# A change to a kernel

A Trainium2 kernel in raw Bass. Each change is traced through the code before it is run; then its result is given, and at the end why.

## The inputs

From the reference program:

~~~python
D_MODEL = 1024
BATCH = 1
SEQ = 256
DEPTH = 2
HEAD_DIM = 64
A_HEADS = 8
A_KV_HEADS = 2
B_GROUPS = ((128, 1), (512, 4), (2048, 16))
B_HEADS_PER_GROUP = 4
B_HEADS = len(B_GROUPS) * B_HEADS_PER_GROUP
GRID_W = 64
ROPE_THETA = 10000.0
Q_BLOCK = 128
N_EXPERTS = 16
N_GROUPS = 4
EXPERTS_PER_GROUP = N_EXPERTS // N_GROUPS
TOP_K = 2
D_EXPERT = 256
LN_EPS = 1e-5
RMS_EPS = 1e-6
DN_ALPHA = (2.0 * DEPTH) ** 0.25
DN_BETA = (8.0 * DEPTH) ** -0.25
A_Q = A_HEADS * HEAD_DIM
A_KV = A_KV_HEADS * HEAD_DIM
B_W = B_HEADS * HEAD_DIM
B_OUT = B_HEADS_PER_GROUP * HEAD_DIM
N_IN = A_Q + 2 * A_KV + 3 * B_W + 2 * D_MODEL
IN_SPLITS = (A_Q, A_Q + A_KV, A_Q + 2 * A_KV, A_Q + 2 * A_KV + B_W,
             A_Q + 2 * A_KV + 2 * B_W, A_Q + 2 * A_KV + 3 * B_W)
CHUNK = 64
N_A_LAYERS = max(1, DEPTH // 2)
N_B_LAYERS = DEPTH - N_A_LAYERS
GLA_HEADS = 4
GLA_DK = D_MODEL // 2 // GLA_HEADS
GLA_DV = D_MODEL // GLA_HEADS
GLA_GATE_RANK = 16
GLA_GATE_TAU = 16.0
DIFF_HEADS = 8
def setup_inputs(seed=0):
    out = dict(first_inputs(seed))
    for name, value in second_inputs(seed + 1).items():
        if name != "x":
            out[name + "_2"] = value
    return out
def setup_inputs(seed=0):
    import zlib
    import numpy as np
    out = dict(_drawn_inputs(seed))
    spreads = {}
    factors = {'b_ada': 3.032,
     'q_norm_g': 8.0,
     'k_norm_g': 8.0,
     'a_b_gate_2': 4.058,
     'a_g_norm_2': 7.878,
     'b_lam_k1_2': 2.88,
     'b_lam_q2_2': 64.0,
     'b_lam_k2_2': 200.0,
     'b_g_sub_2': 22.014,
     'moe_b_group_2': 7.162,
     'moe_b_router_2': 8.0}
    for name, (base, spread) in spreads.items():
        noise = np.random.default_rng([zlib.crc32(name.encode()), seed]).standard_normal(out[name].shape)
        drawn = base * np.exp(spread * noise) if base else spread * noise
        out[name] = jnp.asarray(drawn.astype(out[name].dtype))
    for name, factor in factors.items():
        out[name] = (out[name] * factor).astype(out[name].dtype)
    return out
~~~

## The kernel

This version passes the check below. Parts that the changes do not touch are left out, as marked.

~~~python
import math
from contextlib import ExitStack
import numpy as np
import concourse.bass as bass
from concourse import mybir
F32 = mybir.dt.float32
F32R = mybir.dt.float32r
I32 = mybir.dt.int32
ALU = mybir.AluOpType
ACT = mybir.ActivationFunctionType
AX = mybir.AxisListType.X
P = 128
T = 256
TT = T // P
D = 1024
KD = D // P
DEPTH = 2
# ... lines 18 to 28 left out
DDV = 128
BUCKETS, MAX_DIST = 32, 128
ALPHA = (2.0 * DEPTH) ** 0.25
# ... lines 32 to 37 left out
W = 512
SLOT = 4096
RING = 3
ADA_SLOTS = 6 * D // W
IN_SLOTS = 6
GATE_SLOTS = 4
CAP = P // 2
# ... lines 45 to 48 left out
ADA_IN_MIXER = [[(0, n) for n in range(4, 10)] + [(1, n) for n in range(4)] + [(0, 10), (0, 11)],
                [(1, n) for n in range(4, ADA_SLOTS)]]
ADA_BEHIND_IN = [[0, 1, 1, 2, 2, 3, 4], [0, 1, 2, 3, 4]]
ADA_SUMMED_AFTER_IN = [[1, 2, 2, 3, 3, 4, 5], [1, 2, 3, 4, 5]]
ADA_AROUND_ROPE = [((1, 2), (3, 4), (5, 6)), ((1, 2), (3,), (4,))]
ATTENTION_SLOTS = [
    (("ada", 0), ("gate", 0), ("ada", 1), ("gate", 1), ("ada", 2), ("gate", 2), ("ada", 3), ("gate", 3), ("ada", 4)),
    (("ada", 0), ("gate", 0), ("ada", 1), ("gate", 1), ("ada", 2), ("gate", 2), ("gate", 3))]
# ... lines 57 to 62 stand in the diff
    [("ada_first", len(ADA_FIRST))]
    + [(f"{w}{l}", n) for l in range(DEPTH) for w, n in
     (("in", IN_SLOTS + len(ADA_BEHIND_IN[l])), *((f"{what}{i}_", 1) for what, i in ATTENTION_SLOTS[l]),
      ("pa", 1), ("pb", 1), ("out", 2), ("moe", MOE_SLOTS_1))]
    + [("gla_in", 6), ("gla_out", 2), ("moe2", MOE_SLOTS_2), ("v", 1), ("kvq", 1), ("kvq_rest", 3), ("v_rest", 1), ("diff_out", 2), ("moe3", MOE_SLOTS_2)]
):
    SLOTS[_name] = N_SLOTS
    N_SLOTS += _n
CONST = {}
N_CONST = 0
for _name, _n in (("ident", P), ("eps_ln", 1), ("eps_rms", 1), ("one", 1), ("cos", TT * 32), ("sin", TT * 32),
                  ("later", P), ("before", P), ("place", CAP), ("in_chunk", 2), ("visible", 3 * P),
                  ("behind", 16), ("fold", 32), ("bucket", W), ("dist0", TT * T), ("dist1", T), ("dist2", T),
                  ("spare", W)):
    CONST[_name] = (N_CONST, _n)
    N_CONST += _n
VECS = {}
N_VECS = 0
for _name, _n in (("qn0", HD), ("qn1", HD), ("kn0", HD), ("kn1", HD), ("router_bias", NE),
                  ("lq1", HD), ("lk1", HD), ("lq2", HD), ("lk2", HD), ("b_group0", 4),
                  ("b_router0", NE), ("b_group1", 4), ("b_router1", NE)):
    VECS[_name] = (N_VECS, _n)
    N_VECS += _n
N_EARLY_VECS = VECS["b_group0"][0]
COLS = {}
N_COLS = 0
for _name, _n in (("c", KD), ("router", KD * 32), *((f"mix{l}", 2 * KD) for l in range(DEPTH)),
                  *((f"b_ada{l}", 6 * KD) for l in range(DEPTH)), ("route0", KD * 32), ("route1", KD * 32), ("lr", KD * LR), ("g_sub", 1), ("g_norm", KD),
                  *((f"norm{i}", 2 * KD) for i in range(4))):
    COLS[_name] = (N_COLS, _n)
    N_COLS += _n
N_EARLY_COLS = COLS["route0"][0]
ROWS = {}
N_ROWS = 0
for _name, _n in (("ada0", W), ("ada1", W), ("gate2", W), ("b_gate", W), ("rel", DH)):
    ROWS[_name] = (N_ROWS, _n)
    N_ROWS += _n
def in_slot(l, b):
    return SLOTS[f"in{l}"] + b + sum(x < b for x in ADA_BEHIND_IN[l])
def ada_slot(l, i):
    b = ADA_BEHIND_IN[l][i]
    return in_slot(l, b) + 1 + i - ADA_BEHIND_IN[l].index(b)
def ada_index(l, i):
    return len(ADA_BEHIND_IN[l]) + i
def ada_before(l):
    return len(ADA_FIRST) + sum(len(ADA_IN_MIXER[i]) for i in range(l))
# ... lines 109 to 116 left out
    def made(self, sem):
        self.own[sem.name] = self.own.get(sem.name, 0) + 1
        return self.own[sem.name]
# ... lines 120 to 137 left out
def ring_order():
    banks, rounds, last = [], [], [-RING + b for b in range(RING)] + [None] * len(OPEN)
    for s in range(N_SLOTS):
        for b, spans in OPEN.items():
            inside = any(first <= s < end for first, end in spans)
            if inside and last[b] is None:
                last[b] = -N_SLOTS
            elif not inside:
                last[b] = None
        b = min((b for b in range(BANKS) if last[b] is not None), key=lambda i: last[i])
# ... lines 148 to 160 left out
def build(nc, x, consts, vecs, cols, rows, ln_vecs, stream, rel_rows, out):
    with ExitStack() as ctx:
        def sb(name, n, parts=P):
            return ctx.enter_context(nc.sbuf_tensor(name, [parts, n], F32))
        def sb_twin(name, n, parts=P):
            at = -(-nc.sbuf_base // 32) * 32
            return sb(name, n, parts), nc.alloc_sbuf_tensor_at(f"{name}_r", [parts, n], F32R, offset=at)
        def sem(name):
            return ctx.enter_context(nc.semaphore(name))
# ... lines 170 to 185 stand in the diff
        route = sb("route", 24 * TT * NE)
        comb_slot = sb("comb_slot", PAIRS)
        overflow = ctx.enter_context(nc.sbuf_tensor("overflow", [P, 1], I32))
        neg_max, exp_sum = sb("neg_max", 8), sb("exp_sum", 8)
        lam = sb("lam", 8)
        route_w = sb("route_w", KD * 32)
        row_sums = sb("row_sums", 8 * 32)
        token = sb("token", 8)
        scrap = sb("scrap", DEPTH * ADA_SLOTS + 2)
        warm = sb("warm", 24)
        area, area_r = sb_twin("area", 18432)
        ring.extend(area[:, 18432 - (i + 1) * SLOT:18432 - i * SLOT] for i in range(2))
        ring.append(cst[:, CONST["bucket"][0]:CONST["bucket"][0] + SLOT])
        ring.append(area[:, 1792:1792 + SLOT])
        ring.append(early[:, :])
# ... lines 201 to 204 left out
        def const(name):
            o, n = CONST[name]
            return cst[:, o:o + n]
        def vector_(name):
            o, n = VECS[name]
            return vec_early[:, o:o + n] if o < N_EARLY_VECS else vec[:, o - N_EARLY_VECS:o - N_EARLY_VECS + n]
        def col_at(o, n):
            return col_early[:, o:o + n] if o < N_EARLY_COLS else col[:, o - N_EARLY_COLS:o - N_EARLY_COLS + n]
# ... lines 213 to 251 left out
        Y_HI, Y_LO = (area_r[:, 7680 + D * i:7680 + D * (i + 1)].rearrange("p (a n) -> p a n", a=2) for i in range(2))
        PARTS = area[:, 9728:9728 + T]
        COMB = cut(2048, NE, T)
        ALL_GATE, ALL_UP = (mt_sb[:, D * i:D * (i + 1)].rearrange("p (k n) -> p k n", k=KD) for i in range(2))
        ALL_DOWN, ALL_SILU, ALL_ACT = xn_sb[:, 0:1024], xn_sb[:, 1024:1280], xn_sb[:, 1280:1536]
        GK, GV, GR = cut(0, TT, W), cut(1024, TT, D), cut(3072, TT, D)
# ... lines 258 to 263 left out
        QT2, KT2, V2 = cut(0, 2 * 4, T), cut(2048, 2 * 4, T), cut(4096, TT, D)
# ... lines 265 to 273 left out
        work = [ctx.enter_context(nc.psum_tensor(f"work{i}", [P, W], F32)) for i in range(4)]
        acc = [ctx.enter_context(nc.psum_tensor(f"acc{i}", [P, W], F32)) for i in range(4)]
# ... lines 276 to 282 left out
        first_loaded, inputs_loaded, tables_loaded, consts_set = (
            sem(n) for n in ("first_loaded", "inputs_loaded", "tables_loaded", "consts_set"))
        act_chain, dve_chain, pool_chain = sem("act_chain"), sem("dve_chain"), sem("pool_chain")
        ln_loaded, ln_used, rows_loaded = sem("ln_loaded"), sem("ln_used"), sem("rows_loaded")
        ada_ready, ada_used, silu_spread = (sem(n) for n in ("ada_ready", "ada_used", "silu_spread"))
# ... lines 288 to 327 left out
        block = ctx.enter_context(nc.Block())
# ... lines 329 to 333 left out
        def _(sp):
            sp.dma_start(col_early, cols[:, 0:N_EARLY_COLS]).then_inc(first_loaded, 16)
            sp.dma_start(cst[:, 0:N_EARLY], consts[:, 0:N_EARLY]).then_inc(first_loaded, 16)
            sp.dma_start(col[:, :], cols[:, N_EARLY_COLS:N_COLS]).then_inc(first_loaded, 16)
# ... lines 338 to 341 left out
            for s in range(RING, N_SLOTS):
# ... lines 343 to 345 left out
                elif first_of_span(s) and b == RING + 4:
                    sp.wait_ge(k_decayed, 1)
                elif first_of_span(s):
                    sp.wait_ge(acc_filled, 4 * (2 * sum(s >= SLOTS[name] for name in MOE_NAMES) - 1))
                if nth_round(s) > 1:
                    sp.wait_ge(slot_used[b], nth_round(s) - 1)
                sp.dma_start(ring[b][:, :], stream[s, :, :]).then_inc(slot_loaded[b], 16)
            for t in range(TT):
                sp.wait_ge(out_ready, t + 1)
                sp.dma_start(out[t * P:(t + 1) * P, :], X[:, t, :]).then_inc(out_stored, 16)
            sp.wait_ge(out_stored, 16 * TT)
        @block.gpsimd
        def _(pool):
            pool.memset(ones[:, :], 1.0).then_inc(consts_set, 1)
            pool.memset(silu_wide[:, :], 0.0).then_inc(consts_set, 1)
            def load_ln(n):
                if n:
                    pool.wait_ge(ln_used, n)
                pool.dma_start(LNV, bass.AP(ln_vecs.tensor, n * 2 * D, [[0, P], [D, 2], [1, D]]))\
# ... lines 365 to 370 stand in the diff
                .then_inc(tables_loaded, 16)
            pool.dma_start(cst[:, N_EARLY:CONST["spare"][0]], consts[:, N_EARLY:CONST["spare"][0]]).then_inc(tables_loaded, 16)
            load_ln(0)
            n_chain, n_done = [0], [0]
            def ada(l, i):
                s = SLOTS[f"ada{i}_{l}"]
                n = ada_before(l) + ada_index(l, i)
                pool.wait_ge(slot_loaded[RING_BANK[s]], 16 * nth_round(s))
                a = ada_acc[:, (n % 2) * W:(n % 2 + 1) * W]
                w = slot(s)[:, :]
                by_k = w.rearrange("p (k n) -> p k n", k=KD)
                pool.tensor_tensor(by_k, by_k, silu_c[:, :, None].to_broadcast([P, KD, W]), ALU.mult).then_inc(pool_chain, 1)
                for half in (SLOT // 2, SLOT // 4):
                    pool.wait_ge(pool_chain, n_chain[0] + 1)
                    n_chain[0] += 1
                    pool.tensor_tensor(w[:, 0:half], w[:, 0:half], w[:, half:2 * half], ALU.add).then_inc(pool_chain, 1)
                n_chain[0] += 1
                pool.wait_ge(pool_chain, n_chain[0])
                pool.wait_ge(ada_used, n - 1)
                pool.tensor_tensor(a, w[:, 0:W], w[:, W:2 * W], ALU.add).then_inc(ada_by_pool, 1)
                n_done[0] += 1
                pool.wait_ge(ada_by_pool, n_done[0])
                pool.memset(scrap[:, n:n + 1], 0.0).then_inc(slot_used[RING_BANK[s]], 1)
            def low_part(number):
                pool.wait_ge(x_hi_ready, TT * number + 1)
                pool.tensor_tensor(X_LO[:, 0, :], XN[:, 0, :], X_HI[:, 0, :], ALU.subtract).then_inc(x_lo_ready, 1)
            pool.wait_ge(act_chain, 1)
            for l in range(DEPTH):
                for i in range(ADA_BY_DVE[l], len(ADA_IN_MIXER[l]) - len(ADA_BEHIND_IN[l])):
                    ada(l, i)
# ... lines 401 to 420 left out
        def _(pe):
# ... lines 422 to 425 left out
            pe.wait_ge(consts_set, 2)
# ... lines 427 to 430 left out
            def natural(dst, src, w, c0, n, t, last=None, ks=range(KD)):
# ... lines 432 to 435 left out
                if last is not None:
                    ins.then_inc(last, 1)
            def natural_by_parity(dst, w, c0, n, r, last=None):
# ... lines 439 to 441 left out
                if last is not None:
                    ins.then_inc(last, 1)
            def flipped(dst, src, w, c0, last=None, ks=KD, k0=0, n=P):
# ... lines 445 to 447 left out
                if last is not None:
# ... lines 449 to 488 left out
            def release(s):
                if J.j >= 4:
                    pe.wait_ge(bank_drained[(J.j) % 4], nth(J.j - 4))
                pe.matmul(work[J.j % 4][0:1, 0:1], ones[:, 0:1], ones[:, 0:1], start=True, stop=True)\
                    .then_inc(slot_used[RING_BANK[s]], 1)
            def project_out(name, src, ready, sum_rows=False):
                for t in range(TT):
                    for n in range(2):
# ... lines 497 to 503 left out
                        else:
                            natural(acc[2 * n + t][:, :], src, w, 0, W, t, acc_filled)
                            if sum_rows and n == 0:
                                j, bank, filled = begin()
                                pe.wait_ge(rows_split, C.seen(rows_split))
                                pe.matmul(bank[:, 0:4 * 32], ones[:, :], PB[0][:, 1024:1152], start=True, stop=True).then_inc(filled, 1)
# ... lines 510 to 522 left out
            def route_logits(n, ready, between=None):
# ... lines 524 to 528 left out
                if between is not None:
# ... lines 530 to 533 left out
            def moe(number, fc):
# ... lines 535 to 543 left out
                pe.matmul(bank[:, NE:2 * NE], ones[:, :], chosen[:, 0, :], start=False, stop=True)
                pe.matmul(bank[:, 2 * NE:3 * NE], ones[:, :], chosen[:, 0, :], start=True, stop=False)
                pe.matmul(bank[:, 2 * NE:3 * NE], ones[:, :], chosen[:, 1, :], start=False, stop=True).then_inc(counted, 1)
                if number < DEPTH:
                    pe.wait_ge(late_drained, len(ADA_LATE) * (number + 1))
                def gather(double, kk, bank):
                    pe.wait_ge(sel_ready, 4 * number + double + 1)
                    for k in range(2):
                        c = (2 * kk + k) * P
                        for n, (x_part, t) in enumerate((x_part, t) for x_part in (X_HI, X_LO) for t in range(TT)):
# ... lines 554 to 563 left out
                def up(p):
# ... lines 565 to 572 left out
                    for q in range(fc):
# ... lines 574 to 580 left out
                        for kk in range(ks):
# ... lines 582 to 586 left out
                            for half in range(2 * fc * P // W):
                                for e in range(2):
                                    at = (p % 2 * 2 + e) * CAP
                                    ins = pe.matmul(banks[half][e * CAP:(e + 1) * CAP, :], tokens[:, k, at:at + CAP],
                                                    w[:, kk, e, half * W:(half + 1) * W], start=k == 0, stop=k == KD - 1)
                        ins.then_inc(slot_used[RING_BANK[s]], 1)
                def spread_places(b):
                    for i in range(2):
                        for t in range(TT):
                            at = (2 * b + i) * 2 * CAP
                            ins = pe.transpose(work[3][:, i * T + t * P:i * T + (t + 1) * P],
                                               SEL_F[:, t, at:at + 2 * CAP], ident)
# ... lines 599 to 610 left out
                def scatter(p, ns=range(2)):
                    for n in ns:
                        pe.wait_ge(y_lo_ready, 2 * (before_pairs + p) + n + 1)
                        for t in range(TT):
                            for part in (Y_HI, Y_LO):
                                ins = pe.matmul(acc[2 * n + t][:, :], BACK[:, p, t * P:(t + 1) * P], part[:, n, :],
                                                start=p == 0 and part is Y_HI, stop=p == PAIRS - 1 and part is Y_LO)
# ... lines 618 to 648 left out
                def all_tokens():
# ... lines 650 to 671 left out
                    with pe.Fori(0, PAIRS * steps) as i:
                        pe.wait_ge(rest["loaded"], i * (16 * (2 * fc + 1)) + 16 * (2 * fc + 1))
                        for half, w in enumerate((ALL_GATE, ALL_UP)):
# ... lines 675 to 724 left out
                    ins = pe.matmul(bank[g:g + 32, :], silu_wide[:, 32 * k:32 * (k + 1)], w[:, k, :],
                                    start=k < 4, stop=k >= 4)
                ins.then_inc(filled, 1)
                return i
            ada_done = [0]
            def ada_sums(l, n, bank, filled):
# ... lines 731 to 737 stand in the diff
                    for c in range(4):
                        ins = pe.matmul(bank[:, c:c + 1], a[:, c * P:(c + 1) * P], ones[:, 0:1], start=True, stop=True)
                ins.then_inc(filled, 1)
            def ada_finish(l, n, parts):
                pe.wait_ge(fill_drained[parts % 3], parts // 3 + 1)
                i, bank, filled = fill()
                ada_sums(l, n, bank, filled)
            def ada_late(l):
                for i, n in enumerate(ADA_LATE):
                    pe.wait_ge(ada_by_pool, C.seen(ada_by_pool))
                    ada_sums(l, n, LATE_BANKS[i], late_filled)
            def ada_after_in(l, b):
                for (layer, n), at in zip(ADA_IN_MIXER[l], ADA_SUMMED_AFTER_IN[l]):
                    if at != b:
                        continue
                    pe.wait_ge(ada_ready, C.seen(ada_ready))
                    j, bank, filled = begin()
                    ada_sums(layer, n, bank, filled)
            pe.wait_ge(rows_split, C.seen(rows_split))
            pe.matmul(work[0][:, 0:4 * 32], ones[:, :], area[:, 512:640], start=True, stop=True).then_inc(rows_ready, 1)
# ... lines 758 to 771 left out
            for l in range(DEPTH):
# ... lines 773 to 776 left out
                for b in range(IN_SLOTS):
# ... lines 778 to 789 left out
                    elif b == 0:
                        for t in range(TT):
                            one_natural(s, 0, W, t, last_use=t == 1)
                    elif b == 5:
# ... lines 794 to 797 left out
                    elif l and b == 1:
                        two_flipped(s, T, last_use=True)
                    elif b in (1, 4):
# ... lines 801 to 806 left out
                            else:
                                natural_by_parity(bank[:, t * T:(t + 1) * T], w, T, T, t, filled if t else None)
                        if b == 1:
                            two_flipped(s, T, last_use=True)
                        else:
                            release(s)
                    else:
# ... lines 814 to 820 stand in the diff
                    w = weights(s)
                    j, bank, filled = fill()
                    flipped(bank[:, 0:T], HT, w, i % 2 * T)
                    flipped(bank[:, T:2 * T], HT, w, i % 2 * T + P, filled)
                def ada_end(step):
                    if step < ADA_AT_STEP[l]:
                        done = ada_ready if step < ADA_BY_DVE[l] else ada_by_pool
                        pe.wait_ge(done, C.seen(done))
                        i, bank, filled = fill()
                        ada_sums(*ADA_IN_MIXER[l][ada_index(l, step)], bank, filled)
# ... lines 831 to 849 left out
                def values(v, p, first, last, diagonal=False):
                    bank = acc[3]
                    for kt in range(TT):
                        at, n = (kt * P, P) if diagonal else (0, T)
                        for e in range(2):
                            pe.matmul(bank[HD * e:HD * (e + 1), at:at + n], v[e][:, kt, :], p[e][:, kt, :],
                                      start=first and kt == 0, stop=False)
                        for e in range(2):
                            ins = pe.matmul(bank[HD * e:HD * (e + 1), T + at:T + at + n], ones[:, 0:HD], p[e][:, kt, :],
# ... lines 859 to 950 left out
                wb = slot(sbb)[:, 0:2 * D].rearrange("p (k n) -> p k n", k=2)
# ... lines 952 to 969 left out
            pe.matmul(bank[0:DH, :], rows_("rel", BUCKETS), cst[0:BUCKETS, CONST["bucket"][0]:CONST["bucket"][0] + W],
# ... lines 971 to 982 left out
            for t in range(TT):
                j, bank, filled = begin()
                pe.matmul(bank[:, :], LRT[:, t * P:(t + 1) * P], rows_("gate2", LR), start=True, stop=False)
                pe.matmul(bank[:, :], ones[0:1, :], rows_("b_gate", 1), start=False, stop=True).then_inc(filled, 1)
# ... lines 987 to 1104 left out
            def values_diff(p):
                j, bank, filled = begin()
                for e in range(2):
                    h = 2 * p + e
                    for qt in range(TT):
                        for kt in range(qt + 1):
                            o, at = (e * TT + qt) * DDV, (kt + qt) * P
# ... lines 1112 to 1205 left out
        def _(act):
# ... lines 1207 to 1211 left out
            act.wait_ge(consts_set, 2)
# ... lines 1213 to 1227 left out
            def table_for(func):
                at = warms[0]
# ... lines 1230 to 1288 left out
            def moe(number, fc, func, scale, shift):
# ... lines 1290 to 1321 left out
                def all_tokens():
# ... lines 1323 to 1333 left out
                    with act.Fori(0, PAIRS) as i:
                        for step in range(steps):
# ... lines 1336 to 1344 left out
                            act.dma_start(ALL_DOWN, w[:, o:o + D]).then_inc(rest["loaded"], 16)
# ... lines 1346 to 1366 left out
            def ada_out(l, n, bank, drained, count):
                part, half = n // 2, n % 2
                if part % 3 == 2:
                    act.activation(GAIN[:, part // 3, half * W:half * W + T], bank[:, 0:T], ACT.Copy).then_inc(ada_used, 1)
# ... lines 1371 to 1376 left out
                for c in range(4):
                    ins = act.activation(mod_col[:, o + c:o + c + 1], bank[:, c:c + 1], ACT.Identity,
                                         bias=col_at(b + 4 * n + c, 1))
                    if c == 0:
                        ins.then_inc(ada_used, 1)
# ... lines 1382 to 1386 left out
            def ada_after_in(l, b):
                for (layer, n), at in zip(ADA_IN_MIXER[l], ADA_SUMMED_AFTER_IN[l]):
# ... lines 1389 to 1392 left out
                    ada_out(layer, n, work[j % 4], bank_drained[j % 4], nth(j))
# ... lines 1394 to 1547 left out
            def take_o(t):
                act.wait_ge(o_ready, t + 1)
                act.activation(XN[:, t, 0:W], acc[2][:, :], ACT.Copy)
                act.activation(XN[:, t, W:D], acc[3][:, :], ACT.Copy).then_inc(o_taken, 1)
# ... lines 1552 to 1642 left out
        def _(dve):
# ... lines 1644 to 1647 left out
            dve.wait_ge(consts_set, 2)
# ... lines 1649 to 1668 left out
            def normalised(t):
                for n in range(2):
                    part = slice(n * W, (n + 1) * W)
                    dve.tensor_scalar(XN[:, t, part], X[:, t, part], mean_var[:, 2 * t:2 * t + 1], rstd[:, t:t + 1],
                                      ALU.subtract, ALU.mult).then_inc(xn_ready, 1)
                    C.made(xn_ready)
                dve.wait_ge(xn_ready, C.own[xn_ready.name])
            def full_norm(t):
                dve.scalar_tensor_tensor(XN[:, t, :], X[:, t, :], mean_var[:, 2 * t:2 * t + 1], LNV[:, 0, :],
                                         ALU.subtract, ALU.mult).then_inc(dve_chain, 1)
                dve.wait_ge(dve_chain, C.made(dve_chain))
                take_root(t)
                done = ln_used if t else dve_chain
                dve.scalar_tensor_tensor(X[:, t, :], XN[:, t, :], rstd[:, t:t + 1], LNV[:, 1, :],
                                         ALU.mult, ALU.add).then_inc(done, 1)
                dve.wait_ge(done, C.made(done))
            def row_norm(t):
                if t == 0:
                    dve.wait_ge(ln_loaded, C.seen(ln_loaded, 16))
                dve.scalar_tensor_tensor(X[:, t, :], X[:, t, :], mean_var[:, 2 * t:2 * t + 1], LNV[:, 0, :],
                                         ALU.subtract, ALU.mult).then_inc(dve_chain, 1)
                dve.wait_ge(dve_chain, C.made(dve_chain))
                done = ln_used if t else dve_chain
                dve.scalar_tensor_tensor(X[:, t, :], X[:, t, :], rstd[:, t:t + 1], LNV[:, 1, :],
                                         ALU.mult, ALU.add).then_inc(done, 1)
                dve.wait_ge(done, C.made(done))
            def residual_part(b, gain, order, summed=None):
                n, t = b // 2, b % 2
                dve.wait_ge(acc_filled, acc_seen[0] + order.index(b) + 1)
                xs = X[:, t, n * W:(n + 1) * W]
                if gain is None:
                    dve.scalar_tensor_tensor(xs, xs, ALPHA, acc[b][:, :], ALU.mult, ALU.add).then_inc(acc_drained, 1)
                    dve.wait_ge(acc_drained, C.made(acc_drained))
                else:
# ... lines 1703 to 1705 left out
                    done = dve_chain if summed is None else summed
                    dve.scalar_tensor_tensor(xs, xs, ALPHA, tmp, ALU.mult, ALU.add).then_inc(done, 1)
                    dve.wait_ge(done, C.made(done))
# ... lines 1709 to 1767 left out
            def rows_to_route(number, gain):
                two, n = gain is not None, 20 if gain is None else NE
                order = (0, 2, 1, 3)
                first = 0 if two else 4 + 2 * (number - DEPTH)
                for t in range(TT):
# ... lines 1773 to 1784 left out
                    if two:
                        if t == 0:
                            dve.wait_ge(ln_loaded, C.seen(ln_loaded, 16))
                        after(dve.scalar_tensor_tensor(XN[:, t, :], X[:, t, :], m1, LNV[:, 0, :], ALU.subtract, ALU.mult))
# ... lines 1789 to 1792 left out
                        done = ln_used if t else dve_chain
                        dve.scalar_tensor_tensor(X[:, t, :], XN[:, t, :], r1, LNV[:, 1, :], ALU.mult, ALU.add).then_inc(done, 1)
                        dve.wait_ge(done, C.made(done))
# ... lines 1796 to 1798 left out
                        after(dve.scalar_tensor_tensor(term, row(0, n), back, row(2, n), ALU.mult, ALU.add))
                    after(dve.tensor_scalar(drop, m1, -1.0, None, ALU.mult))
                    if two:
                        after(dve.scalar_tensor_tensor(term, row(1, n), drop, term, ALU.mult, ALU.add))
# ... lines 1803 to 1808 left out
                for t in range(TT):
                    term, logits = ROW_TERM[:, t * n:(t + 1) * n], LOGITS[:, t * n:(t + 1) * n]
                    dve.wait_ge(logits_summed, TT * number + t + 1)
                    if two:
                        after(dve.scalar_tensor_tensor(term, work[1 + t][:, 0:n], token[:, t:t + 1], term, ALU.mult, ALU.add))
                    else:
                        after(dve.tensor_tensor(term, work[1 + t][:, 0:n], term, ALU.add))
                    ins = dve.scalar_tensor_tensor(logits, term, rstd[:, t:t + 1], shift, ALU.mult, ALU.add)
                ins.then_inc(logits_made, 1)
                dve.wait_ge(logits_made, C.made(logits_made))
            def low_part(number):
                dve.wait_ge(x_hi_ready, TT * (number + 1))
                dve.tensor_tensor(X_LO[:, 1, :], XN[:, 1, :], X_HI[:, 1, :], ALU.subtract).then_inc(x_lo_ready, 1)
# ... lines 1822 to 1825 left out
            def ranks(dst, src, a):
                lead = route[:, 14 * 32:14 * 32 + a * 16].rearrange("p (a i j) -> p a i j", a=a, i=4)
                behind = const("behind").rearrange("p (i j) -> p i j", i=4)
                dve.tensor_tensor(lead, src[:, :, None, :].to_broadcast([P, a, 4, 4]), src[:, :, :, None].to_broadcast([P, a, 4, 4]),
                                  ALU.subtract).then_inc(dve_chain, 1)
# ... lines 1831 to 1833 left out
                dve.tensor_reduce(dst, lead, AX, ALU.add).then_inc(dve_chain, 1)
# ... lines 1835 to 1844 left out
            def combine(scores, divisor):
# ... lines 1846 to 1849 left out
                dve.tensor_reduce(top, share, AX, ALU.add).then_inc(dve_chain, 1)
                dve.wait_ge(dve_chain, C.made(dve_chain))
                if divisor is not None:
# ... lines 1853 to 1858 left out
            def route_first(l):
# ... lines 1860 to 1863 left out
                dve.tensor_tensor(sel, scores, bias[:, None, :].to_broadcast([P, TT, NE]), ALU.add).then_inc(dve_chain, 1)
# ... lines 1865 to 1869 left out
                dve.tensor_reduce(best.rearrange("p t g -> p (t g)"), by_group(two), AX, ALU.add).then_inc(dve_chain, 1)
# ... lines 1871 to 1877 left out
            def route_second(l):
                logits = LOGITS.rearrange("p (t n) -> p t n", t=TT)
                rank = rt(5)
                dve.tensor_tensor(gl, logits[:, :, 0:4], vector_(f"b_group{l}")[:, None, :].to_broadcast([P, TT, 4]),
                                         ALU.add).then_inc(dve_chain, 1)
                dve.wait_ge(dve_chain, C.made(dve_chain))
                dve.tensor_tensor(el, logits[:, :, 4:20],
                                         vector_(f"b_router{l}")[:, None, :].to_broadcast([P, TT, NE]), ALU.add).then_inc(dve_chain, 1)
# ... lines 1886 to 1888 left out
            def before_exps():
                dve.tensor_reduce(top_g, gl, AX, ALU.max).then_inc(dve_chain, 1)
                dve.wait_ge(dve_chain, C.made(dve_chain))
                dve.tensor_tensor(ex[:, :, 0:4], gl, top_g[:, :, None].to_broadcast([P, TT, 4]), ALU.subtract).then_inc(dve_chain, 1)
# ... lines 1893 to 1895 left out
                for t in range(TT):
                    ins = dve.tensor_tensor(ex[:, t, 4:20].rearrange("p (g e) -> p g e", g=4), el[:, t].rearrange("p (g e) -> p g e", g=4),
                                            top_e[:, t, :, None].to_broadcast([P, 4, 4]), ALU.subtract)
                ins.then_inc(logit_ready, 1)
                C.made(logit_ready)
            def combine_second():
                dve.wait_ge(exp_ready, C.seen(exp_ready))
                dve.tensor_reduce(top_g, ex[:, :, 0:4], AX, ALU.add).then_inc(dve_chain, 1)
                dve.wait_ge(dve_chain, C.made(dve_chain))
                combine(ex[:, :, 4:20], top_g)
            def experts(number, fc, scale, shift, before_combine, combine_now, between=()):
# ... lines 1907 to 1910 left out
                dve.scalar_tensor_tensor(place, work[2][:, 0:TT * NE].rearrange("p (t n) -> p t n", t=TT), 1.0, chosen,
                                         ALU.add, ALU.mult).then_inc(place_ready, 1)
# ... lines 1913 to 1921 left out
                def take_gathered(double, kk, bank, job):
                    dve.wait_ge(gathered, 16 * number + job + 1)
                    for k in range(2):
                        kd = 2 * kk + k
                        ins = dve.tensor_scalar(XG[double % 2][:, kd, :], bank[:, k * 4 * CAP:(k + 1) * 4 * CAP],
                                                scale[:, kd:kd + 1], shift[:, kd:kd + 1], ALU.mult, ALU.add)
# ... lines 1928 to 1951 left out
                def pair(p):
# ... lines 1953 to 1964 left out
                    for n in range(2):
                        dve.wait_ge(y_hi_ready, 2 * (before_pairs + p) + n + 1)
                        dve.tensor_tensor(Y_LO[:, n, :], banks[n][:, :], Y_HI[:, n, :], ALU.subtract).then_inc(y_lo_ready, 1)
                def all_tokens():
                    steps = 2 * fc
                    over_comb = rt(8)
                    for t in range(TT):
                        dve.tensor_tensor(XN[:, t, :], X_HI[:, t, :], X_LO[:, t, :], ALU.add).then_inc(rest["rest_ready"], 1)
# ... lines 1973 to 1986 left out
                    if p == 4:
                        dve.wait_ge(overflow_ready, C.own[overflow_ready.name])
                        over = dve.value_load(overflow[0:1, 0:1], min_val=0, max_val=1)
                    pair(p)
                    if between and 1 <= p <= TT:
                        between[p - 1]()
# ... lines 1993 to 1999 stand in the diff
                a = ada_acc[:, (n % 2) * W:(n % 2 + 1) * W]
                w = slot(s)[:, :].rearrange("p (k n) -> p k n", k=KD)
# ... lines 2002 to 2013 stand in the diff
            dve.wait_ge(inputs_loaded, 16 * N_INPUTS)
            for t in range(TT):
                stats(t, 0)
                stats(t, 1)
                moments(t)
            for t in range(TT):
                take_root(t)
                normalised(t)
            for l in range(DEPTH):
# ... lines 2023 to 2031 left out
                dve.tensor_reduce(std[:, 0:20], PB[0][:, 0:1280].rearrange("p (h d) -> p h d", d=HD), AX, ALU.add).then_inc(var_ready, 1)
# ... lines 2033 to 2038 left out
                for t in range(TT):
# ... lines 2040 to 2054 left out
                    for part in range(2):
                        c0, c1, op = (cos, sin, ALU.subtract) if part == 0 else (sin, cos, ALU.add)
# ... lines 2057 to 2062 left out
                        for dup in range(2):
                            last = t == 1 and part == 1 and dup == 1
                            done = qk_ready if last else dve_chain
                            dve.tensor_tensor(dst[:, 8 + dup:12:2, :, part], a[:, 8:10], b[:, 8:10], op).then_inc(done, 1)
                            dve.wait_ge(done, C.made(done))
# ... lines 2068 to 2079 left out
                def take_values(at):
# ... lines 2081 to 2083 left out
                    if at < 4:
                        dve.tensor_tensor(OUTT[:, at, :], acc[3][:, 0:T], INV, ALU.mult).then_inc(values_taken, 1)
                    else:
                        by_token = OUTT[:, at, :].rearrange("p (i r) -> p r i", r=2)
                        dve.tensor_tensor(by_token, acc[3][:, 0:T].rearrange("p (r i) -> p r i", r=2),
                                          INV.rearrange("p (r i) -> p r i", r=2), ALU.mult).then_inc(values_taken, 1)
                def scores_b(p, g):
                    dve.wait_ge(scores_ready, C.seen(scores_ready))
                    dist = const(f"dist{g}").rearrange("p (q k) -> p q k", q=TT)
                    for e in range(2):
                        ins = dve.scalar_tensor_tensor(PB_B[p][e][:, :, KEYS_B[g]], dist, -alibi_slope(4 * g + 2 * p + e),
                                                       work[e][:, 0:CONST[f"dist{g}"][1]].rearrange("p (q k) -> p q k", q=TT),
                                                       ALU.mult, ALU.add)
# ... lines 2097 to 2105 left out
                for i in range(ADA_BY_DVE[l]):
                    ada(SLOTS[f"ada{i}_{l}"], ada_before(l) + ada_index(l, i))
# ... lines 2108 to 2133 left out
                for c in range(KD):
# ... lines 2135 to 2140 left out
                    dve.tensor_tensor(MT[:, c, :], tmp[:, 0, :], tmp[:, 1, :], ALU.add).then_inc(mt_ready, 1)
# ... lines 2142 to 2148 left out
                residual_norm(1, "norm" if l < DEPTH - 1 else "columns")
            for t in range(TT):
                row_norm(t)
            for i in range(2):
                dve.tensor_tensor(TMP[:, 0:HD], vector_(f"lq{i + 1}"), vector_(f"lk{i + 1}"), ALU.mult).then_inc(dve_chain, 1)
                dve.wait_ge(dve_chain, C.made(dve_chain))
                done = lam_sums if i else dve_chain
                dve.tensor_reduce(lam[:, i:i + 1], TMP[:, 0:HD], AX, ALU.add).then_inc(done, 1)
                dve.wait_ge(done, C.made(done))
            dve.wait_ge(lam_exps, C.seen(lam_exps))
            dve.tensor_tensor(lam[:, 2:3], lam[:, 1:2], lam[:, 0:1], ALU.subtract).then_inc(dve_chain, 1)
            dve.wait_ge(dve_chain, C.made(dve_chain))
            dve.tensor_scalar(lam[:, 2:3], lam[:, 2:3], LAMBDA_INIT, None, ALU.subtract).then_inc(dve_chain, 1)
            dve.wait_ge(dve_chain, C.made(dve_chain))
            skip(4)
            for t in range(TT):
# ... lines 2165 to 2171 left out
                done = gate_abs if t else dve_chain
                dve.tensor_tensor(TMP[:, t * W:(t + 1) * W], TMP[:, t * W:(t + 1) * W], LOGA[:, t, :], ALU.subtract).then_inc(done, 1)
                dve.wait_ge(done, C.made(done))
            dve.wait_ge(gate_log, C.seen(gate_log))
            dve.tensor_tensor(LOGA.rearrange("p t n -> p (t n)"), LOGA.rearrange("p t n -> p (t n)"), TMP,
                                     ALU.subtract).then_inc(log_decay_ready, 1)
# ... lines 2178 to 2185 left out
            def grow(c):
# ... lines 2187 to 2189 left out
                for h in range(GH):
# ... lines 2191 to 2193 left out
                    else:
                        ins = dve.scalar_tensor_tensor(STATE[c][:, h, :], STATE[c - 1][:, h, :],
                                                       DECAY[:, h, c // 2, c % 2:c % 2 + 1], src, ALU.mult, ALU.add)
                ins.then_inc(state_ready, 1)
            def squares(t):
# ... lines 2199 to 2202 left out
                dve.tensor_reduce(std[:, t * GH:(t + 1) * GH], SQ, AX, ALU.add).then_inc(var_ready, 1)
# ... lines 2204 to 2231 left out
            rows = [lambda: row_norm(0), lambda: row_norm(1)]
            experts(2, F_2 // P, *norm_columns(1), before_exps, combine_second, rows)
# ... lines 2234 to 2237 left out
            for h in range(DH):
                dve.tensor_tensor(RELB[:, h, :], RELB[:, h, :], const("visible"), ALU.add).then_inc(dve_chain, 1)
                dve.wait_ge(dve_chain, C.made(dve_chain))
            skip(4)
            def scores_d(p, m):
                dve.wait_ge(scores_ready, C.seen(scores_ready))
                for e in range(2):
                    h = 2 * p + e
                    ins = dve.scalar_tensor_tensor(SB2[e][:, m * 3 * P:(m + 1) * 3 * P], acc[e][:, 0:3 * P], SCALE,
                                                   RELB[:, h, :], ALU.mult, ALU.add)
# ... lines 2248 to 2278 left out
            def squares_d(p, j, last):
# ... lines 2280 to 2283 left out
                done = var_ready if last else dve_chain
                dve.tensor_reduce(STD2[:, :, 2 * p:2 * p + 2], SQ2, AX, ALU.add).then_inc(done, 1)
                dve.wait_ge(done, C.made(done))
# ... lines 2287 to 2385 left out
def kernel(**inputs):
# ... lines 2387 to 2450 left out
    rows = np.zeros((32, N_ROWS), a["b_ada"].dtype)
# ... lines 2452 to 2473 left out
~~~

## The check

Each version is built for the chip and then run in the instruction-level simulator with its race detector on. The run must end, and the outputs must be finite and agree with the reference within bounds. A version can fail by a data race, a semaphore race, a deadlock, NaN or inf, wrong values, a read of memory that it has not written, or a refusal by the build. The simulator fills memory that was never written with NaN and refuses most reads of bytes that still belong to an earlier tile.

## Change 1, to the kernel above

~~~diff
--- before.py
+++ after.py
@@ -57,6 +57,7 @@
 ADA_AT_STEP = [3, 1]
 ADA_BY_DVE = [1, 0]
 ADA_LATE = [10, 11]
+ADA_SPLIT = [4, 5]
 SLOTS = {}
 N_SLOTS = 0
 for _name, _n in (
@@ -170,16 +171,19 @@
         ring = [sb(f"ring{i}", SLOT) for i in range(RING)]
         x_sb, ln_sb = (sb(n, 2 * D) for n in ("x_sb", "ln_sb"))
         (xn_sb, xn_r), (ht_sb, ht_r), (mt_sb, mt_r) = (sb_twin(n, 2 * D) for n in ("xn_sb", "ht_sb", "mt_sb"))
+        cst_at = -(-nc.sbuf_base // 32) * 32
         cst, vec, col = sb("cst", N_CONST + 2 * D), sb("vec", N_VECS - N_EARLY_VECS), sb("col", N_COLS - N_EARLY_COLS)
         gain_sb = cst[:, N_CONST:N_CONST + 2 * D]
-        early = sb("early", SLOT)
+        early, early_r = sb_twin("early", SLOT)
         row, ada_acc = early[0:32, 0:N_ROWS], early[:, N_ROWS:N_ROWS + 2 * W]
         col_early = early[:, N_ROWS + 2 * W:N_ROWS + 2 * W + N_EARLY_COLS]
         vec_early = early[:, N_ROWS + 2 * W + N_EARLY_COLS:N_ROWS + 2 * W + N_EARLY_COLS + N_EARLY_VECS]
+        ada_lo = early_r[:, N_ROWS:N_ROWS + 2 * W]
+        ada_hi = nc.alloc_sbuf_tensor_at("ada_hi", [P, W], F32R, offset=cst_at + 4 * CONST["spare"][0])
         silu_wide = cst[:, CONST["spare"][0]:CONST["spare"][0] + KD * 32]
         mod_col = sb("mod_col", 4 * KD)
         silu_c = sb("silu_c", KD)
-        ones = sb("ones", P)
+        ones, ones_r = sb_twin("ones", P)
         stat = sb("stat", TT * 12)
         mean_var = sb("mean_var", TT * 2)
         std, rstd = sb("std", 32), sb("rstd", 32)
@@ -365,6 +369,9 @@
                     .then_inc(ln_loaded, 16)
             pool.wait_ge(slot_loaded[RING_BANK[3]], 16 * nth_round(3))
             pool.dma_start(row[:, :], rows).then_inc(rows_loaded, 16)
+            for i, n in enumerate(ADA_SPLIT):
+                at = 32 * (i + 1)
+                pool.dma_start(early[at:at + 1, 0:DEPTH * W], rows[n:n + 1, 0:DEPTH * W]).then_inc(rows_loaded, 16)
             pool.wait_ge(slot_loaded[RING_BANK[5]], 16 * nth_round(5))
             pool.dma_start(vec_early, bass.AP(vecs.tensor, 0, [[0, P], [1, N_EARLY_VECS]])).then_inc(tables_loaded, 16)
             pool.dma_start(vec[:, :], bass.AP(vecs.tensor, N_EARLY_VECS, [[0, P], [1, N_VECS - N_EARLY_VECS]]))\
@@ -731,7 +738,11 @@
                 a = ada_acc[:, (ada_done[0] % 2) * W:(ada_done[0] % 2 + 1) * W]
                 ada_done[0] += 1
                 bias, one_hot = rows_(f"ada{l}", ADA_SLOTS), cst[0:ADA_SLOTS, n:n + 1]
-                if (n // 2) % 3 == 2:
+                if n in ADA_SPLIT:
+                    lo = ada_lo[:, ((ada_done[0] - 1) % 2) * W:((ada_done[0] - 1) % 2 + 1) * W]
+                    pe.matmul(bank[:, :], ones_r[:, :], ada_hi[:, :], start=True, stop=False)
+                    ins = pe.matmul(bank[:, :], ones_r[:, :], lo, start=False, stop=True)
+                elif (n // 2) % 3 == 2:
                     pe.matmul(bank[:, :], ones[:, :], a, start=True, stop=False)
                     ins = pe.matmul(bank[:, :], one_hot.to_broadcast([ADA_SLOTS, P]), bias, start=False, stop=True)
                 else:
@@ -814,7 +825,7 @@
                         two_flipped(s, 0)
                         two_flipped(s, T, last_use=True)
                     if l == 0 and b == 1:
-                        pe.wait_ge(rows_loaded, 16)
+                        pe.wait_ge(rows_loaded, 16 * 3)
                     ada_after_in(l, b)
                 def gate(i):
                     s = SLOTS[f"gate{i // 2}_{l}"]
@@ -1993,7 +2004,7 @@
                 with dve.If(over == 1):
                     all_tokens()
             dve.wait_ge(act_chain, C.seen(act_chain))
-            def ada(s, n):
+            def ada(s, n, layer=None, split=None):
                 dve.wait_ge(slot_loaded[RING_BANK[s]], 16 * nth_round(s))
                 if n >= 2:
                     dve.wait_ge(ada_used, n - 1)
@@ -2002,12 +2013,23 @@
                 dve.tensor_scalar(a, w[:, 0, :], silu_c[:, 0:1], None, ALU.mult).then_inc(dve_chain, 1)
                 dve.wait_ge(dve_chain, C.made(dve_chain))
                 for k in range(1, KD):
-                    done = ada_ready if k == KD - 1 else dve_chain
+                    done = ada_ready if k == KD - 1 and split is None else dve_chain
                     dve.scalar_tensor_tensor(a, w[:, k, :], silu_c[:, k:k + 1], a, ALU.mult, ALU.add).then_inc(done, 1)
                     dve.wait_ge(done, C.made(done))
                 dve.memset(scrap[:, n:n + 1], 0.0).then_inc(slot_used[RING_BANK[s]], 1)
+                if split is not None:
+                    dve.wait_ge(rows_loaded, 16 * 3)
+                    at = 32 * (split + 1)
+                    dve.tensor_tensor(a[at:at + 1, :], a[at:at + 1, :], early[at:at + 1, layer * W:(layer + 1) * W], ALU.add)\
+                        .then_inc(dve_chain, 1)
+                    dve.wait_ge(dve_chain, C.made(dve_chain))
+                    dve.tensor_copy(ada_hi[:, :], a).then_inc(dve_chain, 1)
+                    dve.wait_ge(dve_chain, C.made(dve_chain))
+                    dve.tensor_tensor(ada_lo[:, (n % 2) * W:(n % 2 + 1) * W], a, ada_hi[:, :], ALU.subtract).then_inc(ada_ready, 1)
+                    dve.wait_ge(ada_ready, C.made(ada_ready))
             def ada_behind_in(l, i):
-                ada(ada_slot(l, i), ada_before(l) + i)
+                layer, piece = ADA_IN_MIXER[l][i]
+                ada(ada_slot(l, i), ada_before(l) + i, layer, ADA_SPLIT.index(piece) if piece in ADA_SPLIT else None)
             split_rows_second()
             dve.wait_ge(rows_ready, 1)
             dve.tensor_copy(row_sums[:, 4 * 32:8 * 32], work[0][:, 0:4 * 32])
~~~

### Trace

1. Hunks in order.
 - `ADA_SPLIT = [4, 5]`: names pieces 4 and 5 of each layer's modulation.
 - Allocation: `cst_at`; twins `early_r` and `ones_r`; `ada_lo` over `ada_acc`; a single `ada_hi` [128, 512] F32R over the `spare` columns of `cst`.
 - Pool: two more row DMAs to partitions 32 and 64 of `early`, columns 0:1024, on `rows_loaded`.
 - PE `ada_sums`: pieces 4 and 5 use `ones_r` with `ada_hi` and `lo`, and the one-hot bias matmul goes.
 - PE wait: `rows_loaded` 16 becomes 48.
 - DVE `ada`: takes `layer` and `split`; adds the bias row, the copy to `ada_hi`, and the subtraction into `ada_lo`.
 - `ada_behind_in`: passes the layer and the split index.

2. Space and addresses. The twins add views and no bytes beyond 32-byte rounding. `spare` is 512 columns and `ada_hi` is 512 wide, so it ends where `gain_sb` starts. `cst_at` rounds `nc.sbuf_base` to 32 immediately before `sb("cst", ...)`, the form `sb_twin` uses. `early` holds rows of 4*512 plus `DH`, then 1024 accumulator columns, then the early tables. The partition 32 and 64 rows use columns 0:1024, outside both `row` (partitions 0 to 31) and `ada_acc`. Nothing overlaps there.

3. Does the bias enter once, from the right row? For piece 4, `split` is 0, `at` is 32, and Pool loaded `rows[4:5, 0:1024]` there. For piece 5, `split` is 1, `at` is 64, with row 5. Layer 0 takes columns 0:512 (`ada0`), layer 1 takes 512:1024 (`ada1`). The all-ones matmul sums 128 partitions, so one addition on one partition adds the bias once to every output row. This matches the deleted one-hot product.

4. Do PE and DVE agree on which pieces are split? `ADA_IN_MIXER[0]` begins (0,4), (0,5), and layer 1 begins (1,4), (1,5). Both are indices 0 and 1, below 7 and 5 entries of `ADA_BEHIND_IN`, so they go through `ada_behind_in`. The later pieces 10 and 11 are not in `ADA_SPLIT`. Agreement holds.

5. Operands. The partition 32 addition has output and both inputs at partition 32, so it causes no cross-quadrant reading; likewise at 64. PE reads SBUF and writes one 2 KiB bank, start then accumulate. `ones_r` is read under a twin name after the F32 memset of `ones`; the bytes are 1.0 and `pe.wait_ge(consts_set, 2)` covers them. Whether the builder wants an F32R writer for it is not settled by the printed lines. `ada_lo` overwrites `a` element for element with equal access patterns.

6. Semaphores. `rows_loaded` receives 16 three times; both printed waits take the full 48, so an early completion of one DMA cannot satisfy them. In `ada`, the last k step now raises `dve_chain` and the subtraction raises `ada_ready`, so each call still makes exactly one `ada_ready`. The DVE chain (add, copy, subtract) waits after each step.

7. Does `ada_lo` survive until PE reads it? Sequence numbers start at `ada_before(0) = len(ADA_FIRST)`; the twelve pieces less 4 to 11 leave four, so piece 4 of layer 0 has n = 4 and piece 5 has n = 5. Buffers are 4 % 2 = 0 and 5 % 2 = 1. PE's `ada_done` parity was already used for `a`, and `lo` uses the value before its increment. At n = 6 DVE waits `ada_used` >= 5, which includes the use of n = 4. The double buffer is protected.

8. Does the same wait protect `ada_hi`, which has no `n % 2`? At n = 5 the call waits `dve.wait_ge(ada_used, n - 1)`, that is 4. Each piece raises `ada_used` once in `ada_out`, so 4 is met by sequence numbers 0 to 3. It does not include the use of n = 4. After eight k steps DVE issues `dve.tensor_copy(ada_hi[:, :], a)` for piece 5. PE may still owe `pe.matmul(bank[:, :], ones_r[:, :], ada_hi[:, :], ...)` for piece 4.

9. Can another printed wait order the two? PE sums index 0 after in-slot 1 and index 1 after in-slot 2, from `ADA_SUMMED_AFTER_IN[0] = [1, 2, ...]`. DVE's waits inside `ada` for n = 5 are:
 - `slot_loaded` of the slot behind in-slot 1. That load depends on the `slot_used` of the earlier `ADA_FIRST` slots, which ACT raises in `ada_take`.
 - `ada_used` >= 4, step 8.
 - `rows_loaded` >= 48, Pool DMAs only.
 - its own chain.
 None follows PE's piece 4 matmul. The DVE calls to `ada_behind_in` and the waits between them are left out, as is ACT's placement of the square roots. A root taken by ACT after its `ada_after_in(l, 1)` and awaited by DVE before index 1 would close this.

10. Layer 1: n = 16 and 17, since 4 + 12 = 16. At n = 17 the wait is `ada_used` >= 16, again excluding n = 16. The gap recurs. Between layers, n = 16 waits for 15 uses, which covers n = 5.

11. `silu_wide` is the first 256 columns of `spare`, so piece 4's copy also overwrites it. PE reads it in the matmuls of `ADA_FIRST`. At n = 4 the wait is `ada_used` >= 3, covering uses of 0 to 2. The Trainium skill's TensorE page has matmuls complete in program order, so the wide matmul of piece 3 is covered if it is issued before the finish of piece 2. That order is in lines left out. The extra ring bank over `cst` starts at `bucket`, which is read after both layers, so it does not meet `ada_hi`.

12. Step 8 ranks first: a single `ada_hi` is guarded by a wait sized for two buffers, so writing piece 5 is unordered against reading piece 4 unless an unseen wait between the calls supplies the order. Step 11 is a second, weaker exposure of the same bytes. Arithmetic, rows and counts hold. The forecast is a data race on `ada_hi`, with real room for a pass through the unseen DVE and ACT order.

Verdict before the run: it fails with a data race (chance of passing: 42 in 100).

### Result

The version was refused by the build.

~~~text
AssertionError: SBUF tensor ada_hi_53 offset=116820 not aligned to 32
  line 2492, in kernel: build(nc, aps["x"], aps["consts"], aps["vecs"], aps["cols"], aps["rows"], aps["ln_vecs"], aps["stream"],
  line 182, in build: ada_hi = nc.alloc_sbuf_tensor_at("ada_hi", [P, W], F32R, offset=cst_at + 4 * CONST["spare"][0])
~~~

## Trying a fix

The build refuses `ada_hi` because its byte offset, 116820, is not a multiple of 32. The offset is `cst_at + 4 * CONST["spare"][0]`. The widths in front of `spare` sum to 2549 columns, or 10196 bytes, so `cst_at` is 106624. That start is a multiple of 32, but 10196 leaves 20. The change's `alloc_sbuf_tensor_at("ada_hi", ...)` therefore sets it off: step 2 of the trace checked the rounding of `cst_at` and not the offset added to it. A repair that keeps exactly these columns needs an F32R view of them whose tensor starts aligned. A twin of the whole of `cst`, sliced at `spare`, supplies it, as `early_r` does for `ada_lo`. Padding the table would move constants whose filling is left out, and rounding up inside `spare` would run three columns into `gain_sb`. The other new twins start at rounded bases.

~~~diff
--- before.py
+++ after.py
@@ -172,6 +172,6 @@
         x_sb, ln_sb = (sb(n, 2 * D) for n in ("x_sb", "ln_sb"))
         (xn_sb, xn_r), (ht_sb, ht_r), (mt_sb, mt_r) = (sb_twin(n, 2 * D) for n in ("xn_sb", "ht_sb", "mt_sb"))
-        cst_at = -(-nc.sbuf_base // 32) * 32
-        cst, vec, col = sb("cst", N_CONST + 2 * D), sb("vec", N_VECS - N_EARLY_VECS), sb("col", N_COLS - N_EARLY_COLS)
+        cst, cst_r = sb_twin("cst", N_CONST + 2 * D)
+        vec, col = sb("vec", N_VECS - N_EARLY_VECS), sb("col", N_COLS - N_EARLY_COLS)
         gain_sb = cst[:, N_CONST:N_CONST + 2 * D]
         early, early_r = sb_twin("early", SLOT)
@@ -180,5 +180,5 @@
         vec_early = early[:, N_ROWS + 2 * W + N_EARLY_COLS:N_ROWS + 2 * W + N_EARLY_COLS + N_EARLY_VECS]
         ada_lo = early_r[:, N_ROWS:N_ROWS + 2 * W]
-        ada_hi = nc.alloc_sbuf_tensor_at("ada_hi", [P, W], F32R, offset=cst_at + 4 * CONST["spare"][0])
+        ada_hi = cst_r[:, CONST["spare"][0]:CONST["spare"][0] + W]
         silu_wide = cst[:, CONST["spare"][0]:CONST["spare"][0] + KD * 32]
         mod_col = sb("mod_col", 4 * KD)
~~~

The twin starts at the rounded base of `cst`, so only the slice begins at 10196 bytes, a multiple of the 4-byte element. The columns, the space total and every count stay as they were. The refusal should go. It may have hidden the fault of step 8: the single `ada_hi` is guarded by `ada_used` at `n - 1`, which leaves the previous piece's matmul unordered unless a left-out wait orders it. An F32R read of `ones_r` is a smaller risk. Chance of passing: 50 in 100.

The patched version read memory that it had not written, or went out of bounds.

~~~text
RuntimeError: Attempt to read data for sbuf tensor ones_r_54 (id: 26) accessed memory that's potentially conflicting with
  - ones (line 165, 
~~~

### A second try, on top of the first

The offset refusal is gone, and another fault that it hid shows. The message, cut after `ones (line 165,`, refuses a read of `ones_r_54` because its bytes conflict with `ones`. Pool's `memset` writes them as `ones`, and nothing writes `ones_r` before PE reads it in `ada_sums`. The change's `sb_twin("ones", P)` sets this off. `ada_hi` and `ada_lo` are written through their own views. The F32 matmuls still read `ones`, so this try gives `ones_r` its own bytes and a write ordered before PE's read. A DVE copy supplies it: PE waits for `ada_ready`, which DVE raises later. The second slip is step 8's: before piece 5's copy, `ada_used` at 4 leaves out the use of n = 4. A wait for `n` ahead of the copy into `ada_hi` covers it in both layers.

~~~diff
--- before.py
+++ after.py
@@ -184,5 +184,6 @@
         mod_col = sb("mod_col", 4 * KD)
         silu_c = sb("silu_c", KD)
-        ones, ones_r = sb_twin("ones", P)
+        ones = sb("ones", P)
+        ones_r = ctx.enter_context(nc.sbuf_tensor("ones_r", [P, P], F32R))
         stat = sb("stat", TT * 12)
         mean_var = sb("mean_var", TT * 2)
@@ -2005,4 +2006,6 @@
                     all_tokens()
             dve.wait_ge(act_chain, C.seen(act_chain))
+            dve.tensor_copy(ones_r[:, :], ones[:, :]).then_inc(dve_chain, 1)
+            dve.wait_ge(dve_chain, C.made(dve_chain))
             def ada(s, n, layer=None, split=None):
                 dve.wait_ge(slot_loaded[RING_BANK[s]], 16 * nth_round(s))
@@ -2024,4 +2027,5 @@
                         .then_inc(dve_chain, 1)
                     dve.wait_ge(dve_chain, C.made(dve_chain))
+                    dve.wait_ge(ada_used, n)
                     dve.tensor_copy(ada_hi[:, :], a).then_inc(dve_chain, 1)
                     dve.wait_ge(dve_chain, C.made(dve_chain))
~~~

PE then reads only bytes written as F32R, and each write of `ada_hi` follows the previous use. The new tensor takes 512 bytes per partition; the printed sizes seem to leave room, but left-out allocations could use it up. The stricter wait could deadlock if PE's sum of n = 4 needs DVE work issued after n = 5. The call for n = 6 already waits for that use, behind the same in-slot in layer 0, so a deadlock is unlikely. Chance of passing: 66 in 100.

The patched version passed the check.

The pass confirms the aligned slice, and that a separate `ones_r` which DVE fills clears the read refusal; the patched version was not run on a chip. The patch cures the fault, keeps the split and costs 512 bytes per partition. The added `ada_used` wait is not proven: no run tested it alone. At n = 4 and 16 it is stricter than reuse of `ada_hi` needs, though at n = 4 it also takes in the use of n = 3, the last before the copy overwrites `silu_wide` (step 11). The first try's "Padding the table would move constants" is false: padding just before `spare`, the last entry, moves no loaded constant.

## Why change 1 failed

The builder's rule, stated in the first message, is on where an allocation starts, not on where a slice of it starts. A twin of the whole of `cst` starts at a rounded base, and the same columns are reached by a slice. As a 4-byte operand that slice meets the Trainium skill's SBUF page, which asks for a multiple of the element size.

The second rule is the simulator's: most reads through one tensor of bytes written through another at the same address, this matmul's read among them, are refused as conflicting. The bytes of `ones` already held 1.0, and `pe.wait_ge(consts_set, 2)` ordered the `memset` before PE, so neither the value nor the order was at fault, only the tensor through which the bytes were written. The patched version writes a tensor of its own through `dve.tensor_copy(ones_r[:, :], ones[:, :])`, and PE's wait for `ada_ready` follows it. That copy leaves the same values for PE to read as the twin held; it only meets the simulator's rule.

Before the change, these sums read `ones` through the view that Pool wrote, and the printed lines placed no tensor at a computed offset inside `cst`.

On a chip. The build refuses this version, so no program exists and nothing reaches a chip.

The trace in hindsight. Step 2 went wrong. It found that `cst_at` "rounds `nc.sbuf_base` to 32" and stopped at that term, although `sb_twin` uses the rounded base itself and this line adds a column offset. All the widths in `CONST` are printed, so the remainder could be formed before the run.

Step 5 noticed that `ones_r` is read after a write through `ones`, but accepted it because "the bytes are 1.0" and the wait covers them, and left the writer's type open. The second run refused that read. Equal bytes and a wait did not settle it; the view that wrote them had to be checked too.

The race of steps 8 to 10 was never shown. The first run stopped in the build and the second at the read of `ones_r`. The patched version adds `dve.wait_ge(ada_used, n)`, which takes in the earlier split piece's use at n = 5 and n = 17. Whether an unseen wait already ordered the pair is not shown.

To carry over. When a change places a tensor with `alloc_sbuf_tensor_at` inside another buffer, compute the whole byte offset, the column offset times four included, and take it modulo 32; a rounded base alone does not align the sum. For each twin that is read, also check that the last write to those bytes went through that same twin.
